# A change to a kernel

A Trainium2 kernel in Tile. Each change is traced through the code before it is run; then its result is given, and at the end why.

## The inputs

From the reference program:

~~~python
D_MODEL = 1024
BATCH = 1
SEQ = 2048
DEPTH = 1
DEC_BATCH = 1
DEC_SEQ = 64
PAST_LEN = 1024
CHUNK = 64
D_POOL = D_MODEL // 2
N_POOL_GROUPS = 4
POOL_GROUP = D_POOL // N_POOL_GROUPS
POOL_WINDOWS = (2, 4, 8, 16)
POOL_BUF = max(POOL_WINDOWS) - 1
D_LSTM = D_MODEL - D_POOL
N_HEADS = 4
HEAD_DIM = D_LSTM // N_HEADS
D_MIX = D_POOL + D_LSTM
D_IN = D_POOL + 4 * D_LSTM + 2 * N_HEADS
D_FF = 2816
CONV_W = 3
CONV_BUF = CONV_W - 1
EPS = 1e-6
kernel_name = 'hymba_pool_mlstm_convffn_stream'
_drawn_inputs = setup_inputs
def setup_inputs(seed: int = 0) -> dict:
    key = jax.random.key(seed)
    ks = jax.random.split(key, 32)
    f32 = jnp.float32
    nrm = lambda k, s, sc: jax.random.normal(k, s, f32) * sc
    b_i = nrm(ks[0], (DEPTH, N_HEADS), 0.1)
    b_f = jnp.linspace(3.0, 6.0, N_HEADS, dtype=f32)[None, :] + nrm(ks[1], (DEPTH, N_HEADS), 0.1)
    return {
        'x_prompt': nrm(ks[2], (BATCH, SEQ, D_MODEL), 1.0),
        'x_sample': nrm(ks[3], (DEC_BATCH, DEC_SEQ, D_MODEL), 1.0),
        'state_pool': nrm(ks[4], (DEPTH, DEC_BATCH, POOL_BUF, D_POOL), 1.0),
        'state_mlstm_C': nrm(ks[5], (DEPTH, DEC_BATCH, N_HEADS, HEAD_DIM, HEAD_DIM), 0.1),
        'state_mlstm_n': nrm(ks[6], (DEPTH, DEC_BATCH, N_HEADS, HEAD_DIM), 0.1),
        'state_mlstm_m': jax.random.uniform(ks[7], (DEPTH, DEC_BATCH, N_HEADS), f32, 0.0, 1.0),
        'state_conv': nrm(ks[8], (DEPTH, DEC_BATCH, CONV_BUF, 2 * D_FF), 1.0),
        'c_prompt': nrm(ks[9], (BATCH, D_MODEL), 1.0),
        'c_sample': nrm(ks[10], (DEC_BATCH, D_MODEL), 1.0),
        'w_ada': nrm(ks[11], (DEPTH, D_MODEL, 6 * D_MODEL), 0.5 * D_MODEL ** -0.5),
        'b_ada': nrm(ks[12], (DEPTH, 6 * D_MODEL), 0.01),
        'g_norm1': 1.0 + nrm(ks[13], (DEPTH, D_MODEL), 0.05),
        'w_in': nrm(ks[14], (DEPTH, D_MODEL, D_IN), D_MODEL ** -0.5),
        'b_gate': jnp.concatenate([b_i, b_f], -1),
        'w_pool': nrm(ks[15], (DEPTH, N_POOL_GROUPS, POOL_GROUP, POOL_GROUP), POOL_GROUP ** -0.5),
        's_pool': 1.0 + nrm(ks[16], (DEPTH, D_POOL), 0.05),
        'g_head': 1.0 + nrm(ks[17], (DEPTH, D_LSTM), 0.05),
        'w_out': nrm(ks[18], (DEPTH, D_MIX, D_MODEL), D_MIX ** -0.5),
        'g_norm2': 1.0 + nrm(ks[19], (DEPTH, D_MODEL), 0.05),
        'w_up': nrm(ks[20], (DEPTH, D_MODEL, 2 * D_FF), D_MODEL ** -0.5),
        'w_conv': nrm(ks[21], (DEPTH, CONV_W, 2 * D_FF), CONV_W ** -0.5),
        'b_conv': nrm(ks[22], (DEPTH, 2 * D_FF), 0.01),
        'w_down': nrm(ks[23], (DEPTH, D_FF, D_MODEL), D_FF ** -0.5),
        'g_final': 1.0 + nrm(ks[24], (D_MODEL,), 0.05),
    }
def setup_inputs(seed=0):
    import zlib
    import numpy as np
    out = dict(_drawn_inputs(seed))
    spreads = {}
    factors = {'state_pool': 3.271,
     'state_mlstm_m': 7.52,
     's_pool': 5.561,
     'g_head': 8.0,
     'b_conv': 34.177,
     'state_conv': 4.354}
    for name, (base, spread) in spreads.items():
        noise = np.random.default_rng([zlib.crc32(name.encode()), seed]).standard_normal(out[name].shape)
        drawn = base * np.exp(spread * noise) if base else spread * noise
        out[name] = __import__('jax').numpy.asarray(drawn.astype(out[name].dtype))
    for name, factor in factors.items():
        out[name] = (out[name] * factor).astype(out[name].dtype)
    return out
~~~

## The kernel

This version passes the check below.

~~~python
from contextlib import ExitStack
import numpy as np
import concourse.bass as bass
import concourse.tile as tile
from concourse import mybir
from concourse._compat import with_exitstack
F32 = mybir.dt.float32
F32R = mybir.dt.float32r
AF = mybir.ActivationFunctionType
ALU = mybir.AluOpType
PSUM = bass.MemoryType.PSUM
DRAM = bass.MemoryType.DRAM
P = 128
D = 1024
KD = D // P
TP, TS = 2048, 64
NTOK = TP + TS
GT = 512
NG = TP // GT
TMAX = GT + TS
NF = 22
PARTS = ((0, 8), (8, 16), (16, 22))
EPS = 1e-6
HD = 128
NH = 4
VC = (256, 264)
WN = 4 * 264
NEG = -1.0e30
V_G1, V_G2, V_GF, V_SP, V_GH = 0, 8, 16, 24, 28
V_BC, V_WC, V_BA, V_CP, V_SC = 32, 76, 208, 256, 272
NV = 360
C_ID, C_L127, C_L63, C_CNT = 0, 128, 256, 384
NCST = 448
@with_exitstack
def tile_layer(ctx: ExitStack, tc: tile.TileContext, xT, vecs, cst, rst, rowv, w_ada, w_qkou, w_v, w_pool,
               w_out, w_up, w_down, st_C, st_pool, yT, o_pool, o_C, o_m, o_conv):
    nc = tc.nc
    act, dve, pool, pe = nc.scalar, nc.vector, nc.gpsimd, nc.tensor
    cp = ctx.enter_context(tc.tile_pool(name="cp", bufs=1))
    wp = ctx.enter_context(tc.tile_pool(name="wp", bufs=3))
    hl = ctx.enter_context(tc.tile_pool(name="hl", bufs=2))
    sp = ctx.enter_context(tc.tile_pool(name="sp", bufs=7))
    sm = ctx.enter_context(tc.tile_pool(name="sm", bufs=2))
    pm = ctx.enter_context(tc.tile_pool(name="pm", bufs=4, space=PSUM))
    p2 = ctx.enter_context(tc.tile_pool(name="p2", bufs=4, space=PSUM))
    dr = ctx.enter_context(tc.tile_pool(name="dr", bufs=1, space=DRAM))
    def mm_ps():
        return pm.tile([P, 512], F32, tag="mm", name="mm")
    def m2_ps():
        return p2.tile([P, 512], F32, tag="m2", name="m2")
    def scr():
        return sp.tile([P, TMAX], F32, tag="scr", name="scr")
    bg = ([], [], [])
    def tick(i=0):
        q = bg[i]
        while q:
            try:
                next(q[0])
                return
            except StopIteration:
                q.pop(0)
    def drain(*which):
        for i in which or (0, 1, 2):
            while bg[i]:
                tick(i)
    V = cp.tile([P, NV], F32, tag="V", name="V")
    nc.sync.dma_start(out=V, in_=vecs)
    C = cp.tile([P, NCST], F32, tag="C", name="C")
    nc.sync.dma_start(out=C, in_=cst[:, :NCST])
    RST = cp.tile([4, TMAX], F32, tag="RST", name="RST")
    nc.sync.dma_start(out=RST, in_=rst)
    RV = cp.tile([4, 3], F32, tag="RV", name="RV")
    nc.sync.dma_start(out=RV, in_=rowv)
    ident = C[:, C_ID:C_ID + P]
    ones = cp.tile([P, P], F32, tag="ones", name="ones")
    pool.memset(ones, 1.0)
    half = cp.tile([P, 8], F32, tag="half", name="half")
    pool.memset(half, -0.5)
    ones_r = cp.tile([P, P], F32R, tag="ones_r", name="ones_r")
    dve.tensor_copy(ones_r, ones)
    ident_r = cp.tile([P, P], F32R, tag="ident_r", name="ident_r")
    dve.tensor_copy(ident_r, ident)
    MOD = cp.tile([P, 6, KD, 2], F32, tag="MOD", name="MOD")
    G1 = cp.tile([P, KD, 2], F32, tag="G1", name="G1")
    G2 = cp.tile([P, KD, 2], F32, tag="G2", name="G2")
    GH = cp.tile([P, NH], F32, tag="GH", name="GH")
    dve.tensor_scalar(out=GH, in0=V[:, V_GH:V_GH + NH], scalar1=0.5, scalar2=None, op0=ALU.mult)
    CA = cp.tile([P, KD, 2], F32, tag="CA", name="CA")
    act.activation(CA.rearrange("p k s -> p s k"),
                   V[:, V_CP:V_CP + 16].rearrange("p (s k) -> p s k", s=2), AF.Silu)
    MR = cp.tile([P, 256], F32, tag="MR", name="MR")
    pool.memset(MR, 0.0)
    def modcol(m):
        return lambda k, s: MOD[:, m, k, s:s + 1]
    sh1, gt1, sh2, gt2 = modcol(0), modcol(2), modcol(3), modcol(5)
    def ada(m):
        ps = mm_ps()
        for k in range(KD):
            raw = wp.tile([P, WN], F32, tag="raw", name="raw")
            nc.sync.dma_start(out=raw[:, :1024], in_=w_ada[m, k])
            for j in range(4):
                pe.matmul(ps[32 * j:32 * j + 2, :256], CA[:, k, :], raw[:, j * 256:(j + 1) * 256],
                          start=(k == 0), stop=(k == KD - 1))
            yield
        for j in range(4):
            if j % 2 == 0:
                act.activation(MR[32 * j:32 * j + 2, :], ps[32 * j:32 * j + 2, :256], AF.Copy)
            else:
                dve.tensor_copy(MR[32 * j:32 * j + 2, :], ps[32 * j:32 * j + 2, :256])
        yield
        pt = m2_ps()
        for n in range(2):
            pe.transpose(pt[:, n * P:(n + 1) * P], MR[:, n * P:(n + 1) * P], ident)
        dst = MOD[:, m].rearrange("p (j n) s -> p j n s", n=2)
        bia = V[:, V_BA + m * 8:V_BA + (m + 1) * 8].rearrange("p (j n) -> p j n", n=2)
        for n in range(2):
            src = pt[:, n * P:(n + 1) * P].rearrange("p (j t) -> p j t", t=32)
            dve.tensor_tensor(out=dst[:, :, n, :], in0=src[:, :, 0:2],
                              in1=bia[:, :, n].unsqueeze(2).broadcast_to([P, 4, 2]), op=ALU.add)
        if m in (1, 4):
            Gt, v0 = (G1, V_G1) if m == 1 else (G2, V_G2)
            dve.scalar_tensor_tensor(out=Gt, in0=MOD[:, m], scalar=1.0,
                                     in1=V[:, v0:v0 + 8].unsqueeze(2).broadcast_to([P, KD, 2]),
                                     op0=ALU.add, op1=ALU.mult)
        yield
    class Grp:
        pass
    groups = []
    for g in range(NG):
        o = Grp()
        o.g, o.t0 = g, g * GT
        o.last = g == NG - 1
        o.T = TMAX if o.last else GT
        o.blks = [(0, 288), (288, 576)] if o.last else [(0, GT)]
        o.segs = [(0, GT, 0)] + ([(GT, TMAX, 1)] if o.last else [])
        o.chunks = [(c * P, P, 0) for c in range(4)] + ([(GT, TS, 1)] if o.last else [])
        o.tsegs = [(0, 4, P, 0)] + ([(4, 5, TS, 1)] if o.last else [])
        o.pieces = []
        for bi, (lo, hi) in enumerate(o.blks):
            for (a, b, s) in o.segs:
                l, h = max(lo, a), min(hi, b)
                if l < h:
                    o.pieces.append((bi, l - lo, h - lo, l, h, s))
        groups.append(o)
    U_ORDER = (3, 2, 1, 0)
    stream = []
    for g in range(NG):
        stream += [(w_v[hv][kh], 4 * VC[hv]) for hv in range(2) for kh in range(2)]
        stream += [(w_qkou[b + hd], 1024) for hd in range(NH) for b in (4, 8, 12)]
        stream += [(w_qkou[gi], 1024) for gi in U_ORDER]
        stream += [(w_out[n], 1024) for n in range(KD)]
    for g in range(NG):
        for (f0, f1_) in PARTS:
            for f in range(f0, f1_):
                stream += [(w_up[f], 1024), (w_up[NF + f], 1024)]
            stream += [(w_down[n, :, f0 * P:f1_ * P], (f1_ - f0) * P) for n in range(KD)]
    ready = []
    pos = [0]
    def fetch():
        if pos[0] < len(stream):
            src, n = stream[pos[0]]
            pos[0] += 1
            raw = wp.tile([P, WN], F32, tag="raw", name="raw")
            nc.sync.dma_start(out=raw[:, :n], in_=src)
            wh = wp.tile([P, WN], F32R, tag="wh", name="wh")
            act.activation(wh[:, :n], raw[:, :n], AF.Copy)
            wl = wp.tile([P, WN], F32R, tag="wl", name="wl")
            dve.tensor_tensor(out=wl[:, :n], in0=raw[:, :n], in1=wh[:, :n].bitcast(F32), op=ALU.subtract)
            ready.append((wh, wl))
    def get_w():
        while len(ready) < 2:
            n = len(ready)
            fetch()
            if len(ready) == n:
                break
        return ready.pop(0)
    PASSES = ((0, 0), (0, 1), (1, 0))
    def gemm(ps, W, mv, o, ks=None, first=True, last=True, order=None, late=None):
        order = order or list(range(len(mv)))
        ks = ks or order
        for k in ks:
            if late is not None and k == late:
                drain(0, 2)
            for pi, (a, b) in enumerate(PASSES):
                for bi, (lo, hi) in enumerate(o.blks):
                    pe.matmul(ps[bi][:, :hi - lo], W[a][:, k * P:(k + 1) * P], mv[k][:, b, lo:hi],
                              start=(k == order[0] and pi == 0), stop=(k == order[-1] and pi == 2))
            if order.index(k) % 2 == 1:
                tick(0)
        tick(1)
        tick(2)
    def hl_tile(k):
        return hl.tile([P, 2, TMAX], F32R, tag=f"hl{k}", name=f"hl{k}")
    def split(dst, src, w):
        act.activation(dst[:, 0, :w], src, AF.Copy)
        dve.tensor_tensor(out=dst[:, 1, :w], in0=src, in1=dst[:, 0, :w].bitcast(F32), op=ALU.subtract)
    def sq_acc(ssum, src, T, first):
        if first:
            act.activation(ssum[:, :T], src, AF.Square)
        else:
            s = scr()
            act.activation(s[:, :T], src, AF.Square)
            pool.tensor_tensor(out=ssum[:, :T], in0=ssum[:, :T], in1=s[:, :T], op=ALU.add)
    def ssum_tile():
        return sp.tile([P, TMAX], F32, tag="ssum", name="ssum", bufs=1)
    def rstd_cols(ssum, o, out):
        ps = m2_ps()
        for ti, (lo, n, s) in enumerate(o.chunks):
            pe.matmul(ps[:n, ti:ti + 1], ssum[:, lo:lo + n], ones[:, 0:1], start=True, stop=True)
        for (a, b, n, s) in o.tsegs:
            dve.tensor_scalar(out=out[:n, a:b], in0=ps[:n, a:b], scalar1=1.0 / D, scalar2=EPS,
                              op0=ALU.mult, op1=ALU.add)
            pool.tensor_tensor(out=out[:n, a:b], in0=out[:n, a:b], in1=half[:n, :b - a], op=ALU.pow)
    def bcast(rs, o, box):
        rb = sp.tile([P, TMAX], F32, tag="rb", name="rb", bufs=1)
        dg = scr()
        dh = sp.tile([P, TMAX], F32R, tag="scr", name="dh")
        dl = sp.tile([P, TMAX], F32R, tag="scr", name="dl")
        for (a, b, n, s) in o.tsegs:
            lo = a * P
            w = (b - a) * n
            v = dg[:n, lo:lo + w].rearrange("p (t c) -> p t c", c=n)
            dve.tensor_tensor(out=v, in0=ident[:n, :n].unsqueeze(1).broadcast_to([n, b - a, n]),
                              in1=rs[:n, a:b].unsqueeze(2).broadcast_to([n, b - a, n]), op=ALU.mult)
            act.activation(dh[:n, lo:lo + w], dg[:n, lo:lo + w], AF.Copy)
            dve.tensor_tensor(out=dl[:n, lo:lo + w], in0=dg[:n, lo:lo + w], in1=dh[:n, lo:lo + w].bitcast(F32),
                              op=ALU.subtract)
        yield
        yield
        for (a, b, n, s) in o.tsegs:
            lo = a * P
            w = (b - a) * n
            ps = m2_ps()
            pe.matmul(ps[:, :w], ones_r[:n, :], dh[:n, lo:lo + w], start=True, stop=False)
            pe.matmul(ps[:, :w], ones_r[:n, :], dl[:n, lo:lo + w], start=False, stop=True)
            act.activation(rb[:, lo:lo + w], ps[:, :w], AF.Copy)
        box.append(rb)
        yield
    def modulate(dst, x, k, rb, G, sh, o):
        t = scr()
        for (a, b, s) in o.segs:
            dve.scalar_tensor_tensor(out=t[:, a:b], in0=x[:, a:b], scalar=G[:, k, s:s + 1], in1=rb[:, a:b],
                                     op0=ALU.mult, op1=ALU.mult)
            act.activation(dst[:, 0, a:b], t[:, a:b], AF.Identity, bias=sh(k, s))
            dve.scalar_tensor_tensor(out=dst[:, 1, a:b], in0=t[:, a:b], scalar=sh(k, s),
                                     in1=dst[:, 0, a:b].bitcast(F32), op0=ALU.add, op1=ALU.subtract)
    x2d = dr.tile([KD, P, NTOK], F32, tag="x2d", name="x2d")
    RS2 = cp.tile([P, NG, 5], F32, tag="RS2", name="RS2")
    with ExitStack() as actx:
        a1 = actx.enter_context(tc.tile_pool(name="a1", bufs=1))
        a2 = actx.enter_context(tc.tile_pool(name="a2", bufs=2))
        def load_x(k, o):
            x = scr()
            nc.sync.dma_start(out=x[:, :o.T], in_=xT[k, :, o.t0:o.t0 + o.T])
            return x
        def norm1(o, box):
            ssum = ssum_tile()
            for k in range(KD):
                x = load_x(k, o)
                sq_acc(ssum, x[:, :o.T], o.T, k == 0)
                if k % 4 == 3:
                    yield
            yield
            rs = sm.tile([P, 5], F32, tag="rs", name="rs")
            rstd_cols(ssum, o, rs)
            yield
            yield
            yield from bcast(rs, o, box)
        def norm1_apply(o, box, h):
            for k in range(KD):
                x = load_x(k, o)
                d = hl_tile(k)
                modulate(d, x, k, box[0], G1, sh1, o)
                h.append(d)
                yield
        box, h = [], []
        bg[0].append(norm1(groups[0], box))
        tick(0)
        tick(0)
        bg[1].append(ada(1))
        drain(1)
        drain(0)
        bg[1].append(ada(0))
        drain(1)
        bg[0].append(norm1_apply(groups[0], box, h))
        drain(0)
        WPO = a1.tile([P, 4, P], F32, tag="WPO", name="WPO")
        nc.sync.dma_start(out=WPO, in_=w_pool)
        mask_r = a1.tile([P, 512], F32R, tag="mask_r", name="mask_r")
        E_r = a1.tile([36, NH, P], F32R, tag="E_r", name="E_r")
        for (dst, c0, np_) in ((mask_r, 0, P), (E_r.rearrange("p h n -> p (h n)"), 512, 36)):
            t = scr()
            nc.sync.dma_start(out=t[:np_, :512], in_=cst[:np_, NCST + c0:NCST + c0 + 512])
            dve.tensor_copy(dst, t[:np_, :512])
        R4 = a1.tile([P, TMAX], F32, tag="R4", name="R4")
        pool.memset(R4, 0.0)
        RHL = a1.tile([36, TMAX], F32R, tag="RHL", name="RHL")
        pool.memset(RHL.bitcast(F32), 0.0)
        M = a1.tile([4, TMAX + 2], F32, tag="M", name="M")
        pool.memset(M[:, 0:1], 0.0)
        dve.tensor_copy(M[:, GT + 1:GT + 2], RV[:, 2:3])
        CS = a1.tile([P, 2, NH, 129], F32, tag="CS", name="CS")
        pool.memset(CS[:, 0], 0.0)
        nc.sync.dma_start(out=CS[:, 1], in_=st_C)
        UH = a1.tile([P, 2, 4, 16], F32, tag="UH", name="UH")
        pool.memset(UH[:, 0], 0.0)
        nc.sync.dma_start(out=UH[:, 1], in_=st_pool)
        PO = a1.tile([P, 2, 4, 15], F32, tag="PO", name="PO")
        def proj_v(o, h):
            nt = len(o.chunks)
            va = a1.tile([P, 5, NH, 129], F32, tag="va", name="va")
            pool.memset(va[:, :, :, 128:129], 1.0)
            gt = sm.tile([P, 5, 8], F32, tag="gt", name="gt")
            for hv in range(2):
                cols = VC[hv]
                ps = [mm_ps() if ti < 4 else m2_ps() for ti in range(nt)]
                for kh in range(2):
                    W = get_w()
                    for ti, (lo, n, s) in enumerate(o.chunks):
                        for k4 in range(4):
                            for pi, (a, b) in enumerate(PASSES):
                                pe.matmul(ps[ti][:n, :cols], h[4 * kh + k4][:, b, lo:lo + n],
                                          W[a][:, k4 * cols:(k4 + 1) * cols],
                                          start=(kh == 0 and k4 == 0 and pi == 0),
                                          stop=(kh == 1 and k4 == 3 and pi == 2))
                        tick(0)
                    tick(1)
                for ti, (lo, n, s) in enumerate(o.chunks):
                    if hv == 1:
                        dve.tensor_copy(gt[:n, ti, :], ps[ti][:n, 256:264])
                    act.activation(va[:n, ti, 2 * hv:2 * hv + 2, 0:128],
                                   ps[ti][:n, :256].rearrange("p (h v) -> p h v", v=128), AF.Copy)
            return va, gt
        def gate_rows(o, gt, cols):
            T = o.T
            ir, z = scr(), scr()
            for (a, b, n, s) in o.tsegs:
                pi_, pf_ = m2_ps(), m2_ps()
                for ti in range(a, b):
                    c0 = (ti - a) * n
                    pe.transpose(pi_[:4, c0:c0 + n], gt[:n, ti, 0:4], ident[:n, :n])
                    pe.transpose(pf_[:4, c0:c0 + n], gt[:n, ti, 4:8], ident[:n, :n])
                w = (b - a) * n
                act.activation(ir[:4, a * P:a * P + w], pi_[:4, :w], AF.Identity, bias=RV[:, 0:1])
                dve.tensor_scalar(out=z[:4, a * P:a * P + w], in0=pf_[:4, :w], scalar1=RV[:, 1:2], scalar2=None,
                                  op0=ALU.add)
            e = scr()
            dve.scalar_tensor_tensor(out=e[:4, :T], in0=z[:4, :T], scalar=-1.0, in1=z[:4, :T],
                                     op0=ALU.mult, op1=ALU.max)
            act.activation(e[:4, :T], e[:4, :T], AF.Exp, scale=-1.0)
            act.activation(e[:4, :T], e[:4, :T], AF.Ln, bias=1.0)
            lf = z
            dve.scalar_tensor_tensor(out=lf[:4, :T], in0=z[:4, :T], scalar=0.0, in1=e[:4, :T],
                                     op0=ALU.min, op1=ALU.subtract)
            b_ = scr()
            dve.tensor_tensor_scan(out=b_[:4, :T], data0=RST[:, :T], data1=lf[:4, :T], initial=0.0,
                                   op0=ALU.mult, op1=ALU.add)
            mo = [1, GT + 2]
            for (a, b, s) in o.segs:
                w = b - a
                m0 = mo[s]
                if s == 0 and o.g > 0:
                    dve.tensor_copy(M[:, 0:1], M[:, GT:GT + 1])
                dve.tensor_tensor_scan(out=M[:, m0:m0 + w], data0=lf[:4, a:b], data1=ir[:4, a:b],
                                       initial=M[:, m0 - 1:m0], op0=ALU.add, op1=ALU.max)
            cc = e
            dve.tensor_tensor(out=cc[:4, :T], in0=ir[:4, :T], in1=b_[:4, :T], op=ALU.subtract)
            act.activation(R4[0:4, :T], cc[:4, :T], AF.Copy)
            r = ir
            for (a, b, n, s) in o.tsegs:
                lo, w, m0 = a * P, (b - a) * n, mo[s]
                dve.tensor_tensor(out=r[:4, lo:lo + w], in0=b_[:4, lo:lo + w], in1=M[:, m0:m0 + w], op=ALU.subtract)
                act.activation(R4[64:68, lo:lo + w], M[:, m0:m0 + w], AF.Copy, scale=-1.0)
                def v3(ap):
                    return ap.rearrange("p (t c) -> p t c", c=n)
                mp = v3(M[:, m0 - 1:m0 - 1 + w])[:, :, 0:1].broadcast_to([4, b - a, n])
                dve.tensor_tensor(out=v3(R4[32:36, lo:lo + w]), in0=v3(r[:4, lo:lo + w]), in1=mp, op=ALU.add)
                rl = v3(r[:4, lo:lo + w])[:, :, n - 1:n].broadcast_to([4, b - a, n])
                dve.tensor_tensor(out=v3(R4[96:100, lo:lo + w]), in0=v3(cc[:4, lo:lo + w]), in1=rl, op=ALU.add)
            act.activation(RHL[0:4, :T], r[:4, :T], AF.Copy)
            dve.tensor_tensor(out=RHL[32:36, :T], in0=r[:4, :T], in1=RHL[0:4, :T].bitcast(F32), op=ALU.subtract)
            for _ in range(7):
                yield
            CL = sm.tile([P, 5, 4, 4], F32, tag="CL", name="CL")
            GL = sm.tile([P, 20], F32, tag="GL", name="GL")
            for (a, b, n, s) in o.tsegs:
                pt = m2_ps()
                for ti in range(a, b):
                    pe.transpose(pt[:n, (ti - a) * P:(ti - a + 1) * P], R4[:, ti * P:ti * P + n], ident)
                for qn in range(4):
                    src = pt[:n, :(b - a) * P].rearrange("p (t c) -> p t c", c=P)[:, :, 32 * qn:32 * qn + 4]
                    if qn == 0:
                        dve.tensor_copy(CL[:n, a:b, qn, :], src)
                    else:
                        act.activation(CL[:n, a:b, qn, :], src, AF.Exp)
            yield
            yield
            pb = m2_ps()
            for (a, b, n, s) in o.tsegs:
                sel = C[:n, (C_L127 if s == 0 else C_L63):][:, :P]
                pe.matmul(pb[:, 4 * a:4 * b], sel, CL[:n, a:b, 1, :], start=True, stop=True)
            dve.tensor_copy(GL[:, :4 * len(o.chunks)], pb[:, :4 * len(o.chunks)])
            cols += [CL, GL]
            yield
        def evac(o, ps, dst, fn, **kw):
            for bi, (lo, hi) in enumerate(o.blks):
                act.activation(dst[:, lo:hi], ps[bi][:, :hi - lo], fn, **kw)
        def proj(o, h):
            W = get_w()
            ps = [mm_ps() for _ in o.blks]
            gemm(ps, W, h, o)
            return ps
        def proj_qko(o, h):
            q = a2.tile([P, TMAX], F32, tag="q", name="q")
            evac(o, proj(o, h), q, AF.Copy)
            k = a2.tile([P, TMAX], F32, tag="k", name="k")
            evac(o, proj(o, h), k, AF.Copy, scale=HD ** -0.5)
            th = a2.tile([P, TMAX], F32, tag="th", name="th")
            evac(o, proj(o, h), th, AF.Tanh, scale=0.5)
            return q, k, th
        def lstm(o, hd, qko, va, cols, mix):
            T = o.T
            q, k, th = qko
            CL, GL = cols
            at = a2.tile([P, TMAX], F32, tag="at", name="at")
            kw = a2.tile([P, 5, P], F32, tag="kw", name="kw")
            nd = a2.tile([P, 5, 129], F32, tag="nd", name="nd")
            for (a, b, n, s) in o.tsegs:
                lo, w = a * P, (b - a) * n
                pr = m2_ps()
                pe.matmul(pr[:n, :w], E_r[:, hd, :n], RHL[:, lo:lo + w], start=True, stop=False)
                pe.matmul(pr[:n, :w], ident_r[:n, :n], mask_r[:n, :w], start=False, stop=True)
                for ti in range(a, b):
                    c0 = (ti - a) * n
                    act.activation(at[:n, ti * P:ti * P + n], pr[:n, c0:c0 + n], AF.Exp, bias=CL[:n, ti, 0, hd:hd + 1])
            yield
            for (a, b, n, s) in o.tsegs:
                lo, w = a * P, (b - a) * n
                pk = m2_ps()
                for ti in range(a, b):
                    pe.transpose(pk[:n, (ti - a) * P:(ti - a + 1) * P], k[:, ti * P:ti * P + n], ident)
                dve.tensor_tensor(out=kw[:n, a:b, :], in0=pk[:n, :(b - a) * P].rearrange("p (t c) -> p t c", c=P),
                                  in1=CL[:n, a:b, 3, hd:hd + 1].broadcast_to([n, b - a, P]), op=ALU.mult)
            yield
            for (a, b, n, s) in o.tsegs:
                lo, w = a * P, (b - a) * n
                pq = m2_ps()
                for ti in range(a, b):
                    c0 = (ti - a) * n
                    pe.matmul(pq[:n, c0:c0 + n], k[:, ti * P:ti * P + n], q[:, ti * P:ti * P + n],
                              start=True, stop=True)
                dve.tensor_tensor(out=at[:n, lo:lo + w], in0=at[:n, lo:lo + w], in1=pq[:n, :w], op=ALU.mult)
            yield
            yield
            sq = sm.tile([P, 5], F32, tag="sq", name="sq")
            for ti, (lo, n, s) in enumerate(o.chunks):
                pc = p2.tile([P, 3, 129], F32, tag="m2", name="pc")
                pe.matmul(pc[:, 2, :], kw[:n, ti, :], va[:n, ti, hd, :], start=True, stop=True)
                pe.matmul(pc[:n, 1, :], q[:, lo:lo + n], CS[:, s, hd, :], start=True, stop=True)
                pe.matmul(pc[:n, 0, :], at[:n, lo:lo + n], va[:n, ti, hd, :], start=True, stop=True)
                dve.scalar_tensor_tensor(out=CS[:, s, hd, :], in0=CS[:, s, hd, :],
                                         scalar=GL[:, ti * 4 + hd:ti * 4 + hd + 1], in1=pc[:, 2, :],
                                         op0=ALU.mult, op1=ALU.add)
                act.activation(nd[:n, ti, :], pc[:n, 0, :], AF.Copy)
                dve.scalar_tensor_tensor(out=nd[:n, ti, :], in0=pc[:n, 1, :], scalar=CL[:n, ti, 1, hd:hd + 1],
                                         in1=nd[:n, ti, :], op0=ALU.mult, op1=ALU.add)
                jk = sm.tile([P, P], F32, tag="jk", name="jk")
                act.activation(jk[:n, :], nd[:n, ti, 0:128], AF.Square, accum_out=sq[:n, ti:ti + 1])
                yield
            dd = sm.tile([P, 5], F32, tag="dd", name="dd")
            rc = sm.tile([P, 5], F32, tag="rc", name="rc")
            sf = sm.tile([P, 5], F32, tag="sf", name="sf")
            for (a, b, n, s) in o.tsegs:
                den = nd[:n, a:b, 128]
                dve.scalar_tensor_tensor(out=dd[:n, a:b], in0=den, scalar=-1.0, in1=den, op0=ALU.mult, op1=ALU.max)
                dve.tensor_tensor(out=dd[:n, a:b], in0=dd[:n, a:b], in1=CL[:n, a:b, 2, hd], op=ALU.max)
                dve.reciprocal(out=rc[:n, a:b], in_=dd[:n, a:b])
                dve.tensor_tensor(out=sf[:n, a:b], in0=rc[:n, a:b], in1=rc[:n, a:b], op=ALU.mult)
                dve.scalar_tensor_tensor(out=sf[:n, a:b], in0=sq[:n, a:b], scalar=1.0 / HD, in1=sf[:n, a:b],
                                         op0=ALU.mult, op1=ALU.mult)
                dve.tensor_scalar(out=sf[:n, a:b], in0=sf[:n, a:b], scalar1=EPS, scalar2=None, op0=ALU.add)
                pool.tensor_tensor(out=sf[:n, a:b], in0=sf[:n, a:b], in1=half[:n, :b - a], op=ALU.pow)
                dve.tensor_tensor(out=sf[:n, a:b], in0=sf[:n, a:b], in1=rc[:n, a:b], op=ALU.mult)
                hs = nd[:n, a:b, 0:128]
                dve.tensor_tensor(out=hs, in0=hs, in1=sf[:n, a:b].unsqueeze(2).broadcast_to([n, b - a, P]),
                                  op=ALU.mult)
            yield
            yield
            yield
            hp = scr()
            for (a, b, n, s) in o.tsegs:
                lo, w = a * P, (b - a) * n
                ph = m2_ps()
                for ti in range(a, b):
                    c0 = (ti - a) * n
                    pe.transpose(ph[:, c0:c0 + n], nd[:n, ti, 0:128], ident[:n, :n])
                act.activation(hp[:, lo:lo + w], ph[:, :w], AF.Copy, scale=GH[:, hd:hd + 1])
            dve.scalar_tensor_tensor(out=hp[:, :T], in0=th[:, :T], scalar=1.0, in1=hp[:, :T],
                                     op0=ALU.add, op1=ALU.mult)
            split(mix, hp[:, :T], T)
            yield
        UE = 16 + GT + 16 + TS
        def poolmix(o, gi, ps, mix):
            w = 2 << gi
            u = a1.tile([P, UE], F32, tag="u", name="u")
            s1 = a1.tile([P, UE], F32, tag="s1", name="s1")
            s2 = a1.tile([P, UE], F32, tag="s2", name="s2")
            E = UE if o.last else 16 + GT
            pool.tensor_copy(u[:, 0:16], UH[:, 0, gi, :])
            uo = (16, GT + 32)
            for (bi, pa, pb, a, b, s) in o.pieces:
                d0 = uo[s] + a - (GT if s else 0)
                act.activation(u[:, d0:d0 + b - a], ps[bi][:, pa:pb], AF.Copy)
            if o.last:
                pool.tensor_copy(u[:, 16 + GT:32 + GT], UH[:, 1, gi, :])
                pool.tensor_copy(PO[:, 0, gi, :], u[:, GT + 1:GT + 16])
                pool.tensor_copy(PO[:, 1, gi, :], u[:, UE - 15:UE])
            else:
                pool.tensor_copy(UH[:, 0, gi, :], u[:, GT:GT + 16])
            cur, sh, st = u, 1, 1
            bufs = [s1, s2]
            for i in range(gi + 1):
                nx = bufs[i % 2]
                pool.tensor_tensor(out=nx[:, st:E], in0=cur[:, st:E], in1=cur[:, st - sh:E - sh], op=ALU.add)
                cur = nx
                sh *= 2
                st += sh
            df = scr()
            for (a, b, s) in o.segs:
                d0 = uo[s]
                n = b - a
                if o.g == 0:
                    dve.tensor_tensor(out=df[:, 0:16], in0=cur[:, 16:32],
                                      in1=C[:, C_CNT + 16 * gi:C_CNT + 16 * gi + 16], op=ALU.mult)
                    dve.tensor_tensor(out=df[:, 0:16], in0=df[:, 0:16], in1=u[:, 16:32], op=ALU.subtract)
                    a, d0, n = 16, 32, n - 16
                dve.scalar_tensor_tensor(out=df[:, a:b], in0=cur[:, d0:d0 + n], scalar=1.0 / w, in1=u[:, d0:d0 + n],
                                         op0=ALU.mult, op1=ALU.subtract)
            yield
            sc = V[:, V_SP + gi:V_SP + gi + 1]
            for (lo, hi) in o.blks:
                pp = m2_ps()
                pe.matmul(pp[:, :hi - lo], WPO[:, gi, :], df[:, lo:hi], start=True, stop=True)
                act.activation(mix[:, 0, lo:hi], pp[:, :hi - lo], AF.Copy, scale=sc)
                dve.scalar_tensor_tensor(out=mix[:, 1, lo:hi], in0=pp[:, :hi - lo], scalar=sc,
                                         in1=mix[:, 0, lo:hi].bitcast(F32), op0=ALU.mult, op1=ALU.subtract)
            yield
        def stat2(o, ssum):
            yield
            yield
            rstd_cols(ssum, o, RS2[:, o.g, :])
            yield
        def outproj(o, mix):
            ssum = ssum_tile()
            for n in range(KD):
                x = load_x(n, o)
                W = get_w()
                ps = [mm_ps() for _ in o.blks]
                gemm(ps, W, mix, o, order=[4, 5, 6, 7, 3, 2, 1, 0], late=0 if n == 0 else None)
                for (bi, pa, pb, a, b, s) in o.pieces:
                    dve.scalar_tensor_tensor(out=x[:, a:b], in0=ps[bi][:, pa:pb], scalar=gt1(n, s), in1=x[:, a:b],
                                             op0=ALU.mult, op1=ALU.add)
                nc.sync.dma_start(out=x2d[n, :, o.t0:o.t0 + o.T], in_=x[:, :o.T])
                sq_acc(ssum, x[:, :o.T], o.T, n == 0)
            bg[0].append(stat2(o, ssum))
        for o in groups:
            drain(1)
            va, gt = proj_v(o, h)
            drain(0)
            if o.g < 3:
                bg[1].append(ada(2 + o.g))
            elif o.g == 3:
                pass
            cols = []
            bg[0].append(gate_rows(o, gt, cols))
            mix = [hl_tile(k) for k in range(KD)]
            box, hn = [], []
            for hd in range(NH):
                qko = proj_qko(o, h)
                if hd == 0:
                    drain(0)
                bg[0].append(lstm(o, hd, qko, va, cols, mix[4 + hd]))
                if hd == 1 and o.g == 0:
                    bg[1].append(ada(5))
                if hd == 2 and not o.last:
                    bg[1].append(norm1(groups[o.g + 1], box))
            for gi in U_ORDER:
                ps = proj(o, h)
                pg = poolmix(o, gi, ps, mix[gi])
                next(pg)
                bg[2].append(pg)
            drain(1)
            if not o.last:
                bg[1].append(norm1_apply(groups[o.g + 1], box, hn))
            outproj(o, mix)
            h = hn
        drain()
        nc.sync.dma_start(out=o_pool, in_=PO)
        nc.sync.dma_start(out=o_C, in_=CS)
        nc.sync.dma_start(out=o_m[0], in_=M[:, GT:GT + 1])
        nc.sync.dma_start(out=o_m[1], in_=M[:, TMAX + 1:TMAX + 2])
    with ExitStack() as fctx:
        f1 = fctx.enter_context(tc.tile_pool(name="f1", bufs=1))
        f2 = fctx.enter_context(tc.tile_pool(name="f2", bufs=2))
        UC = f1.tile([P, 2 * NF, 2], F32, tag="UC", name="UC")
        pool.memset(UC, 0.0)
        OC = f1.tile([P, 2, 2 * NF, 2], F32, tag="OC", name="OC")
        EX = 2 + GT + 2 + TS
        def conv(o, f, ps, tag):
            ext = f2.tile([P, EX], F32, tag="e" + tag, name="e" + tag)
            pool.tensor_copy(ext[:, 0:2], UC[:, f, :])
            uo = (2, GT + 4)
            for (bi, pa, pb, a, b, s) in o.pieces:
                d0 = uo[s] + a - (GT if s else 0)
                act.activation(ext[:, d0:d0 + b - a], ps[bi][:, pa:pb], AF.Copy)
            if o.last:
                pool.tensor_copy(ext[:, GT + 2:GT + 4], V[:, V_SC + 2 * f:V_SC + 2 * f + 2])
                pool.tensor_copy(OC[:, 0, f, :], ext[:, GT:GT + 2])
                pool.tensor_copy(OC[:, 1, f, :], ext[:, EX - 2:EX])
            else:
                pool.tensor_copy(UC[:, f, :], ext[:, GT:GT + 2])
            E = EX - 2 if o.last else GT
            t = f2.tile([P, EX], F32, tag="t" + tag, name="t" + tag)
            def wc(j):
                return V[:, V_WC + 44 * j + f:V_WC + 44 * j + f + 1]
            act.activation(t[:, :E], ext[:, 2:2 + E], AF.Identity, scale=wc(2), bias=V[:, V_BC + f:V_BC + f + 1])
            for j in (1, 0):
                dve.scalar_tensor_tensor(out=t[:, :E], in0=ext[:, j:j + E], scalar=wc(j), in1=t[:, :E],
                                         op0=ALU.mult, op1=ALU.add)
            return t
        def up(o, h, f, tag):
            W = get_w()
            ps = [mm_ps() for _ in o.blks]
            gemm(ps, W, h, o)
            return conv(o, f, ps, tag)
        def load_x2(o):
            x3 = []
            for k in range(KD):
                x = f2.tile([P, TMAX], F32, tag=f"x{k}", name=f"x{k}")
                nc.sync.dma_start(out=x[:, :o.T], in_=x2d[k, :, o.t0:o.t0 + o.T])
                x3.append(x)
            return x3
        def norm2_apply(o, x3, box, h):
            for k in range(KD):
                d = hl_tile(k)
                modulate(d, x3[k], k, box[0], G2, sh2, o)
                h.append(d)
                yield
        def final(o, x3, ssum):
            T = o.T
            yield
            rs = sm.tile([P, 5], F32, tag="rs", name="rs")
            rstd_cols(ssum, o, rs)
            yield
            yield
            box = []
            yield from bcast(rs, o, box)
            rb = box[0]
            for k in range(KD):
                dve.scalar_tensor_tensor(out=x3[k][:, :T], in0=x3[k][:, :T], scalar=V[:, V_GF + k:V_GF + k + 1],
                                         in1=rb[:, :T], op0=ALU.mult, op1=ALU.mult)
                nc.sync.dma_start(out=yT[k, :, o.t0:o.t0 + T], in_=x3[k][:, :T])
                if k % 2:
                    yield
        x3 = load_x2(groups[0])
        box, h = [], []
        bg[0].append(bcast(RS2[:, 0, :], groups[0], box))
        drain()
        bg[0].append(norm2_apply(groups[0], x3, box, h))
        drain()
        for o in groups:
            T = o.T
            for pi, (f0, f1_) in enumerate(PARTS):
                nf = f1_ - f0
                lastp = pi == len(PARTS) - 1
                av = []
                if lastp and not o.last:
                    drain(0)
                    x3n = load_x2(groups[o.g + 1])
                    box, hn = [], []
                    bg[0].append(bcast(RS2[:, o.g + 1, :], groups[o.g + 1], box))
                for f in range(f0, f1_):
                    ta = up(o, h, f, "a")
                    tg = up(o, h, NF + f, "g")
                    E = EX - 2 if o.last else GT
                    act.activation(tg[:, :E], tg[:, :E], AF.Silu)
                    pr = scr()
                    pool.tensor_tensor(out=pr[:, :GT], in0=ta[:, :GT], in1=tg[:, :GT], op=ALU.mult)
                    if o.last:
                        pool.tensor_tensor(out=pr[:, GT:T], in0=ta[:, GT + 2:E], in1=tg[:, GT + 2:E], op=ALU.mult)
                    d = hl_tile(f - f0)
                    split(d, pr[:, :T], T)
                    av.append(d)
                if lastp and not o.last:
                    drain(0)
                    bg[1].append(norm2_apply(groups[o.g + 1], x3n, box, hn))
                if lastp:
                    ssum = ssum_tile()
                def down_evac(n, ps):
                    for (bi, pa, pb, a, b, s) in o.pieces:
                        dve.scalar_tensor_tensor(out=x3[n][:, a:b], in0=ps[bi][:, pa:pb], scalar=gt2(n, s),
                                                 in1=x3[n][:, a:b], op0=ALU.mult, op1=ALU.add)
                    if lastp:
                        sq_acc(ssum, x3[n][:, :T], T, n == 0)
                order = list(range(nf))
                Ws = [get_w(), get_w()]
                pss = [[m2_ps() for _ in o.blks] for _ in Ws]
                for W, ps in zip(Ws, pss):
                    gemm(ps, W, av, o, ks=order[:-1], order=order)
                for n, (W, ps) in enumerate(zip(Ws, pss)):
                    gemm(ps, W, av, o, ks=order[-1:], order=order)
                    down_evac(n, ps)
                for n in range(2, KD):
                    W = get_w()
                    ps = [m2_ps() for _ in o.blks]
                    gemm(ps, W, av, o)
                    down_evac(n, ps)
            drain()
            bg[0].append(final(o, x3, ssum))
            if not o.last:
                x3, h = x3n, hn
        drain()
        nc.sync.dma_start(out=o_conv, in_=OC)
def _constants():
    c = np.zeros((P, NCST + 1024), np.float32)
    c[:, C_ID:C_ID + P] = np.eye(P)
    c[127, C_L127:C_L127 + P] = 1.0
    c[63, C_L63:C_L63 + P] = 1.0
    for g in range(4):
        cnt = np.minimum(2 << g, np.arange(16) + 1).astype(np.float32)
        c[:, C_CNT + 16 * g:C_CNT + 16 * g + 16] = np.float32(1.0) / cnt
    s = np.arange(P)
    m = np.where(s[:, None] > s[None, :], NEG, 0.0)
    c[:, NCST:NCST + 512] = np.tile(m, (1, 4))
    for h in range(NH):
        c[h, NCST + 512 + h * P:NCST + 512 + (h + 1) * P] = 1.0
        c[32 + h, NCST + 512 + h * P:NCST + 512 + (h + 1) * P] = 1.0
    return c
def kernel(**inputs):
    import concourse.bacc as _bacc
    import concourse.tile as _tile
    from concourse.bass_utils import run_bass_kernel_spmd as _run
    i = {k: np.asarray(v) for k, v in inputs.items()}
    def col(a):
        return a.reshape(-1, P).T
    def blocks(w, nk):
        nb = w.shape[1] // P
        return np.ascontiguousarray(w.reshape(nk, P, nb, P).transpose(2, 1, 0, 3)).reshape(nb, P, nk * P)
    w_in = i["w_in"][0]
    v_cols = [w_in[:, 1536:1792], np.concatenate([w_in[:, 1792:2048], w_in[:, 2560:2568]], 1)]
    sc = i["state_conv"][0, 0].reshape(2, 44, P).transpose(2, 1, 0).reshape(P, 88)
    arrays = {
        "xT": np.concatenate([i["x_prompt"][0], i["x_sample"][0]], 0).T.reshape(KD, P, NTOK),
        "vecs": np.concatenate([
            col(i["g_norm1"][0]), col(i["g_norm2"][0]), col(i["g_final"]), col(i["s_pool"][0]), col(i["g_head"][0]),
            col(i["b_conv"][0]), col(i["w_conv"][0]), col(i["b_ada"][0]), col(i["c_prompt"][0]),
            col(i["c_sample"][0]), sc], 1),
        "cst": _constants(),
        "rst": np.tile((np.arange(TMAX) % P != 0).astype(np.float32), (4, 1)),
        "rowv": np.stack([i["b_gate"][0, :4], i["b_gate"][0, 4:], i["state_mlstm_m"][0, 0]], 1),
        "w_ada": i["w_ada"][0].reshape(KD, P, 6, 1024).transpose(2, 0, 1, 3),
        "w_qkou": blocks(np.concatenate([w_in[:, :1536], w_in[:, 2048:2560]], 1), KD),
        "w_v0": v_cols[0].reshape(2, 4, P, 256).transpose(0, 2, 1, 3).reshape(2, P, 1024),
        "w_v1": v_cols[1].reshape(2, 4, P, 264).transpose(0, 2, 1, 3).reshape(2, P, 1056),
        "w_pool": i["w_pool"][0].transpose(1, 0, 2),
        "w_out": blocks(i["w_out"][0], KD),
        "w_up": blocks(i["w_up"][0], KD),
        "w_down": blocks(i["w_down"][0], NF),
        "st_C": np.concatenate([i["state_mlstm_C"][0, 0].transpose(2, 0, 1),
                                i["state_mlstm_n"][0, 0].T[:, :, None]], 2),
        "st_pool": np.pad(i["state_pool"][0, 0].T.reshape(4, P, 15).transpose(1, 0, 2), ((0, 0), (0, 0), (1, 0))),
    }
    arrays = {k: np.ascontiguousarray(v) for k, v in arrays.items()}
    outs = {"yT": (KD, P, NTOK), "o_pool": (P, 2, 4, 15), "o_C": (P, 2, NH, 129), "o_m": (2, NH, 1),
            "o_conv": (P, 2, 2 * NF, 2)}
    nc = _bacc.Bacc("TRN2", target_bir_lowering=False, num_devices=1)
    a = {k: nc.dram_tensor(k, v.shape, mybir.dt.from_np(v.dtype), kind="ExternalInput").ap() for k, v in arrays.items()}
    w_v = (a.pop("w_v0"), a.pop("w_v1"))
    b = {k: nc.dram_tensor(k, s, F32, kind="ExternalOutput").ap() for k, s in outs.items()}
    with _tile.TileContext(nc) as tc:
        tile_layer(tc, w_v=w_v, **a, **b)
    r = _run(nc, [arrays], core_ids=[0]).results[0]
    y = r["yT"].reshape(D, NTOK).T
    res = [np.ascontiguousarray(y[:TP])[None], np.ascontiguousarray(y[TP:])[None]]
    for s in range(2):
        Cn = r["o_C"][:, s]
        res += [
            np.ascontiguousarray(r["o_pool"][:, s].transpose(2, 1, 0).reshape(15, 512))[None, None],
            np.ascontiguousarray(Cn[:, :, :128].transpose(1, 2, 0))[None, None],
            np.ascontiguousarray(Cn[:, :, 128].T)[None, None],
            np.ascontiguousarray(r["o_m"][s, :, 0])[None, None],
            np.ascontiguousarray(r["o_conv"][:, s].transpose(2, 1, 0).reshape(2, 5632))[None, None],
        ]
    return tuple(res)
~~~

## The check

Each version is built for the chip and then run in the instruction-level simulator with its race detector on. The run must end, and the outputs must be finite and agree with the reference within bounds. A version can fail by a data race, a semaphore race, a deadlock, NaN or inf, wrong values, a read of memory that it has not written, or a refusal by the build. The simulator fills memory that was never written with NaN and refuses most reads of bytes that still belong to an earlier tile. Tile gives a tile its slot at its first write; tiles of one tag take their slots in the order in which the code first writes them, while other ready work may be reordered; a deadlock over slots is found when the kernel is built.

## Change 1, to the kernel above

~~~diff
--- before.py
+++ after.py
@@ -50,7 +50,7 @@
         return p2.tile([P, 512], F32, tag="m2", name="m2")
     def scr():
         return sp.tile([P, TMAX], F32, tag="scr", name="scr")
-    bg = ([], [], [])
+    bg = ([], [], [], [])
     def tick(i=0):
         q = bg[i]
         while q:
@@ -60,7 +60,7 @@
             except StopIteration:
                 q.pop(0)
     def drain(*which):
-        for i in which or (0, 1, 2):
+        for i in which or (0, 1, 2, 3):
             while bg[i]:
                 tick(i)
     V = cp.tile([P, NV], F32, tag="V", name="V")
@@ -93,11 +93,14 @@
     def modcol(m):
         return lambda k, s: MOD[:, m, k, s:s + 1]
     sh1, gt1, sh2, gt2 = modcol(0), modcol(2), modcol(3), modcol(5)
-    def ada(m):
+    def ada(m, bufs=None):
         ps = mm_ps()
         for k in range(KD):
-            raw = wp.tile([P, WN], F32, tag="raw", name="raw")
-            nc.sync.dma_start(out=raw[:, :1024], in_=w_ada[m, k])
+            if bufs is None:
+                raw = wp.tile([P, WN], F32, tag="raw", name="raw")
+                nc.sync.dma_start(out=raw[:, :1024], in_=w_ada[m, k])
+            else:
+                raw = bufs[k]
             for j in range(4):
                 pe.matmul(ps[32 * j:32 * j + 2, :256], CA[:, k, :], raw[:, j * 256:(j + 1) * 256],
                           start=(k == 0), stop=(k == KD - 1))
@@ -185,10 +188,13 @@
                 for bi, (lo, hi) in enumerate(o.blks):
                     pe.matmul(ps[bi][:, :hi - lo], W[a][:, k * P:(k + 1) * P], mv[k][:, b, lo:hi],
                               start=(k == order[0] and pi == 0), stop=(k == order[-1] and pi == 2))
-            if order.index(k) % 2 == 1:
+            if order.index(k) in (1, 2, 4, 6, 7):
                 tick(0)
-        tick(1)
-        tick(2)
+        for i in (1, 3):
+            tick(i)
+        for gen in list(bg[2]):
+            if next(gen, 0) == 0:
+                bg[2].remove(gen)
     def hl_tile(k):
         return hl.tile([P, 2, TMAX], F32R, tag=f"hl{k}", name=f"hl{k}")
     def split(dst, src, w):
@@ -273,17 +279,40 @@
                 modulate(d, x, k, box[0], G1, sh1, o)
                 h.append(d)
                 yield
+        def big(k):
+            return hl_tile(k).bitcast(F32).rearrange("p a t -> p (a t)")
+        o0 = groups[0]
+        x0, c1, c0 = [], [], []
+        for k in range(KD):
+            x0.append(big(k))
+            nc.sync.dma_start(out=x0[k][:, :GT], in_=xT[k, :, 0:GT])
+        for k in range(KD):
+            c1.append(big(k))
+            nc.sync.dma_start(out=c1[k][:, :1024], in_=w_ada[1, k])
+        ssum = ssum_tile()
+        for k in range(KD):
+            sq_acc(ssum, x0[k][:, :GT], GT, k == 0)
+        rs = sm.tile([P, 5], F32, tag="rs", name="rs")
+        rstd_cols(ssum, o0, rs)
+        for _ in ada(1, c1):
+            pass
+        for k in range(KD):
+            c0.append(big(k))
+            nc.sync.dma_start(out=c0[k][:, :1024], in_=w_ada[0, k])
         box, h = [], []
-        bg[0].append(norm1(groups[0], box))
-        tick(0)
-        tick(0)
-        bg[1].append(ada(1))
-        drain(1)
-        drain(0)
-        bg[1].append(ada(0))
-        drain(1)
-        bg[0].append(norm1_apply(groups[0], box, h))
-        drain(0)
+        for _ in bcast(rs, o0, box):
+            pass
+        for k in range(KD):
+            dve.tensor_tensor(out=x0[k][:, :GT], in0=x0[k][:, :GT], in1=box[0][:, :GT], op=ALU.mult)
+        for _ in ada(0, c0):
+            pass
+        for k in range(KD):
+            d = hl_tile(k)
+            act.activation(d[:, 0, :GT], x0[k][:, :GT], AF.Identity, scale=G1[:, k, 0:1], bias=sh1(k, 0))
+            dve.tensor_scalar(out=x0[k][:, :GT], in0=x0[k][:, :GT], scalar1=G1[:, k, 0:1], scalar2=sh1(k, 0),
+                              op0=ALU.mult, op1=ALU.add)
+            dve.tensor_tensor(out=d[:, 1, :GT], in0=x0[k][:, :GT], in1=d[:, 0, :GT].bitcast(F32), op=ALU.subtract)
+            h.append(d)
         WPO = a1.tile([P, 4, P], F32, tag="WPO", name="WPO")
         nc.sync.dma_start(out=WPO, in_=w_pool)
         mask_r = a1.tile([P, 512], F32R, tag="mask_r", name="mask_r")
@@ -452,6 +481,7 @@
                 dve.tensor_tensor(out=at[:n, lo:lo + w], in0=at[:n, lo:lo + w], in1=pq[:n, :w], op=ALU.mult)
             yield
             yield
+            yield
             sq = sm.tile([P, 5], F32, tag="sq", name="sq")
             for ti, (lo, n, s) in enumerate(o.chunks):
                 pc = p2.tile([P, 3, 129], F32, tag="m2", name="pc")
@@ -484,8 +514,8 @@
                 hs = nd[:n, a:b, 0:128]
                 dve.tensor_tensor(out=hs, in0=hs, in1=sf[:n, a:b].unsqueeze(2).broadcast_to([n, b - a, P]),
                                   op=ALU.mult)
-            yield
-            yield
+            for _ in range(4 - len(o.segs)):
+                yield
             yield
             hp = scr()
             for (a, b, n, s) in o.tsegs:
@@ -525,6 +555,7 @@
                 cur = nx
                 sh *= 2
                 st += sh
+            yield
             df = scr()
             for (a, b, s) in o.segs:
                 d0 = uo[s]
@@ -556,7 +587,7 @@
                 x = load_x(n, o)
                 W = get_w()
                 ps = [mm_ps() for _ in o.blks]
-                gemm(ps, W, mix, o, order=[4, 5, 6, 7, 3, 2, 1, 0], late=0 if n == 0 else None)
+                gemm(ps, W, mix, o, order=[4, 5, 6, 7, 3, 2, 1, 0], late=1 if n == 0 else None)
                 for (bi, pa, pb, a, b, s) in o.pieces:
                     dve.scalar_tensor_tensor(out=x[:, a:b], in0=ps[bi][:, pa:pb], scalar=gt1(n, s), in1=x[:, a:b],
                                              op0=ALU.mult, op1=ALU.add)
@@ -568,7 +599,7 @@
             va, gt = proj_v(o, h)
             drain(0)
             if o.g < 3:
-                bg[1].append(ada(2 + o.g))
+                bg[3].append(ada(2 + o.g))
             elif o.g == 3:
                 pass
             cols = []
@@ -581,8 +612,8 @@
                     drain(0)
                 bg[0].append(lstm(o, hd, qko, va, cols, mix[4 + hd]))
                 if hd == 1 and o.g == 0:
-                    bg[1].append(ada(5))
-                if hd == 2 and not o.last:
+                    bg[3].append(ada(5))
+                if hd == 0 and not o.last:
                     bg[1].append(norm1(groups[o.g + 1], box))
             for gi in U_ORDER:
                 ps = proj(o, h)
~~~

### Trace

1. The hunks, in the diff's order.
- `bg` gains a fourth queue, and `drain()` covers it.
- `ada(m, bufs)` may read preloaded buffers instead of `raw` tiles.
- `gemm` ticks queue 0 at positions 1, 2, 4, 6, 7. It then ticks queues 1 and 3 once and steps every generator in `bg[2]`.
- The prologue is rewritten with `big(k)`: views of `hl{k}` tiles (bufs=2) hold x0, then c1, c0 and d.
- `lstm` gains one yield before its chunks, and its later yields become `4 - len(o.segs)` plus one.
- `poolmix` yields before `df`.
- `late` goes from 0 to 1.
- `ada(2+g)` and `ada(5)` move to `bg[3]`; `norm1` of the next group is appended at hd 0 instead of hd 2.

2. `big(k)`: an hl tile is [P, 2, 576] of 4 bytes, so the flat view has 1152 contiguous elements. x0 uses 512 and c1/c0 use 1024. The bitcast makes the view F32, as the source is, so the DMA casts nothing. Every later read stays inside the written range: `x0[k][:, :GT]`, and `raw[:, j*256:(j+1)*256]` with j up to 3. The ada matmul has F32 on both sides. The F32R operands of later gemms come from new d tiles, written by `act.activation` and `dve.tensor_tensor` as F32R.

3. Can four tiles of one tag with two slots deadlock?
- x0 takes slot A and c1 slot B.
- c0 is written third while x0 is still needed. c1's last reader is `ada(1, c1)`, whose needs are CA, V and PSUM, none of which depends on c0, so B comes free.
- d is fourth. c0's readers in `ada(0, c0)` end before it, so d takes B while x0 stays in A until the subtraction.
- mix then takes A.

This needs a free slot to be handed out rather than a fixed rotation. The original kernel settles that: ada's `mm` bank stayed open across eight later gemms with bufs=4, which a rotation could not serve. The c0 DMAs wait on the sync queue, but only loads needed later stand behind them.

4. Prologue order.
- `sq_acc` writes `ssum` at k=0 by Square, then adds.
- `rstd_cols` reads it and fills `rs[:, 0:4]`.
- `ada(1)` writes MOD[:,1] and G1.
- `bcast` is run to its end, so `box[0]` exists before the multiply by `box[0][:, :GT]`.
- `ada(0)` writes MOD[:,0] before `sh1(k, 0)` is read.

d's high part is the rounded G1·x+sh. x0 is then overwritten with the full-precision value, after ACT has read it (a dependency that Tile tracks), and the low part is the difference. That matches `modulate` up to rounding, and the low part absorbs ACT's fused rounding. Group 0 has only segment 0, so column 0 of G1 is right. Pointer scalars of [P,1] F32 are legal on both engines, as the Trainium skill's VectorE page states for VectorE's scalar operands and its ScalarE page for `scale` and `bias`. The name `c0` is later reused as a loop variable, after the generator has finished.

5. Is MOD[:,2] written before outproj of group 0 reads `gt1`, now that `drain(1)` no longer covers ada? ada has ten working steps: eight k, one copy, one transpose with the add. Sixteen gemms (12 qko, 4 u) tick queue 3 before outproj, so ada(2) ends at tick 10. Tick 11 meets StopIteration, pops it and begins ada(5), which ends at tick 20 of the group's 24.

6. Could ada hold an `mm` bank when `proj_v` takes all four? By step 5 nothing in group 0 remains at tick 24. Groups 1 and 2 each run one ada, done at tick 10; group 3 has none. While ada is open, single-block groups use one `mm` tile per gemm, with three banks left. No cycle. Raw tiles are still requested and consumed in code order.

7. Are mix[4..7] written before outproj's k = 4, 5, 6, 7? Those reads now precede the drain at k=1, as they preceded the one at k=0.
- A head on one segment: at, kw, product, two idle, four chunks (nexts 6 to 9), norm at 10, idle 11 to 13, `split` at 14.
- The last group: chunks at 6 to 10, norm at 11, idle 12 and 13, `split` at 14.

Three gemms give 15 ticks, so head 0 ends in qko1, head 1 in qko2 and head 2 in qko3. Head 3 has 20 ticks in the four u gemms. All four are emitted in time.

8. mix[0..3] and the single-buffered `u`, `s1`, `s2`. pg3 runs its pool sums after its own gemm. The gemm of gi=2 ends by running pg3's df stage, and only then does pg2 write a new `u`; the old `u` and `cur` are read first. At the end of gi=1, pg3 writes mix[3] and pg2 does df. At the end of gi=0, pg2 writes mix[2] and pg1 does df. Left over are pg1's matmul stage and pg0's df and matmul. Outproj's order is 4,5,6,7,3,2,1,0: mix[3] and mix[2] are ready, and `drain(0, 2)` at k=1 emits mix[1] and mix[0] first. A yield gives None, and `None == 0` is false, so `next(gen, 0) == 0` removes only finished generators.

9. Earlier `norm1`, single-buffered `ssum` and `rb`. The previous `ssum` belongs to outproj of g-1; its stat2 is emitted by `drain(0)` after `proj_v`. norm1 starts after that and reads its own ssum before outproj takes the next. It needs about nine ticks and has thirteen gemms, so `rb` exists before `norm1_apply`, which `drain(1)` at the next group finishes. gate_rows is drained before norm1 is appended, so its four `scr` tiles do not coincide with dg, dh and dl. Beside those come at most hp and a temporary: within seven.

10. FFN ticks. In the last group `pss` holds all four `m2` banks. Would a queued generator want one there? `final` of group 2 has about a dozen steps, and the 16 up gemms of the first part give 80 ticks. It ends well before. `norm2_apply` uses no PSUM.

11. Pools and shapes do not grow. The riskiest new access is d's write into a two-slot `hl` tag while x0 lives. It closes because c0's last read, in `for _ in ada(0, c0)`, precedes it. Next comes `gt1` without a drain, closed by 16 ticks against ten steps. No fault was found, so the forecast is a pass; the remaining doubt is the slot order in the prologue.

Verdict before the run: it passes the check (chance of passing: 88 in 100).

### Result

The version passed the check.

## Why change 1 passed

A near version read memory that it had not written, or went out of bounds:

~~~text
RuntimeError: Attempt to read data for sbuf tensor hl2_597 (id: 96) accessed memory that's potentially conflicting with
  - hl2_115 (line 196, id: 23)
~~~

From that version to this one:

~~~diff
--- before.py
+++ after.py
@@ -191,6 +191,9 @@
             if order.index(k) in (1, 2, 4, 6, 7):
                 tick(0)
-        for i in (1, 2, 3):
+        for i in (1, 3):
             tick(i)
+        for gen in list(bg[2]):
+            if next(gen, 0) == 0:
+                bg[2].remove(gen)
     def hl_tile(k):
         return hl.tile([P, 2, TMAX], F32R, tag=f"hl{k}", name=f"hl{k}")
@@ -585,5 +588,5 @@
                 W = get_w()
                 ps = [mm_ps() for _ in o.blks]
-                gemm(ps, W, mix, o, order=[4, 5, 6, 7, 3, 2, 1, 0], late=0 if n == 0 else None)
+                gemm(ps, W, mix, o, order=[4, 5, 6, 7, 3, 2, 1, 0], late=1 if n == 0 else None)
                 for (bi, pa, pb, a, b, s) in o.pieces:
                     dve.scalar_tensor_tensor(out=x[:, a:b], in0=ps[bi][:, pa:pb], scalar=gt1(n, s), in1=x[:, a:b],
~~~

The fragile place is the new `yield` in `poolmix` before `df = scr()`. The `next(pg)` after each `proj` now emits only the pool sums; the `df` stage and the matmul stage that writes `mix` need two more steps.

The near version gave `bg[2]` one step per gemm, to the head of the queue only. In `U_ORDER`, gi=2 stepped pg3's df, gi=1 pg3's matmul, and gi=0 popped pg3 and stepped pg2's df. Outproj read `mix[3]`, then `mix[2]`, before `late=0` drained at the last k. `mix[2]` had no write yet. That fits the message: `hl2_597` has no bytes of its own, and the address still belongs to `hl2_115`. That `hl2_597` is `mix[2]` follows from the code: of the tiles of tag `hl2`, only `mix[2]` is read before a write to it is emitted.

Here `for gen in list(bg[2])` steps every generator: by the end of gi=0, `mix[3]` and `mix[2]` are emitted. `late=1` then emits `mix[1]` and `mix[0]` ahead of their reads; with `late=0`, `mix[1]` would be read unwritten (not run).

In the kernel before the change, `next(pg)` included df, so one tick per gemm emitted `mix[3]`, `mix[2]` and `mix[1]`, and `late=0` covered the last.

The deciding rule, that a tile must be written in emitted order before a matmul reads it as an operand, rests on the code and the message.

On a chip. No chip run of this version is shown, and a pass in the simulator leaves that open.

The trace in hindsight. The decisive step is 8. Its schedule recounts correctly: pg3's matmul at the end of gi=1, pg2's at gi=0, and "pg1's matmul stage and pg0's df and matmul" left to the drain at k=1, ahead of reads of `mix[1]` and `mix[0]`. No step in it fails. The counts also hold: ten ada steps in sixteen gemms, `split` at step 14 of 15 ticks, eight norm1 steps in thirteen gemms (the ninth `next`, which the trace's "about nine" includes, only ends the generator). Step 11 called the prologue's `hl` slots the riskiest place, while the near version broke in the step 8 schedule. The remaining doubt over the prologue's slot order is settled for the build and the simulator by the pass.

To carry over. When a yield is added to a generator that writes a matmul operand, recount the steps each queued generator gets before each k is read, and compare with where the late drain falls in the gemm's `order`.
